# A change to a kernel

A Trainium2 kernel in Tile. Each change is traced through the code before it is run; then its result is given, and at the end why.

## The inputs

From the reference program:

~~~python
D_MODEL = 1024
BATCH = 1
SEQ = 512
DEPTH = 2
GRID_W = 64
CTX_LEN = 256
HEAD_DIM = 64
NA_HEADS = 8
NA_WIN_ROWS = 8
NA_WIN_COLS = 16
GQA_Q_HEADS = 8
GQA_KV_HEADS = 2
Q_BLOCK = 128
ROPE_THETA = 10000.0
ROPE_AXIS_DIM = HEAD_DIM // 2
NA_DIM = NA_HEADS * HEAD_DIM
GQA_Q_DIM = GQA_Q_HEADS * HEAD_DIM
GQA_KV_DIM = GQA_KV_HEADS * HEAD_DIM
ATT_SPLITS = (NA_DIM, 2 * NA_DIM, 3 * NA_DIM, 3 * NA_DIM + GQA_Q_DIM, 3 * NA_DIM + GQA_Q_DIM + GQA_KV_DIM)
ATT_IN = 3 * NA_DIM + GQA_Q_DIM + 2 * GQA_KV_DIM
RWKV_HEADS = 8
RWKV_HEAD = 64
RWKV_DIM = RWKV_HEADS * RWKV_HEAD
DECAY_LORA = 32
ICLR_LORA = 32
GATE_LORA = 96
RWKV_GN_EPS = 64e-5
RWKV_IN = 4 * RWKV_DIM
MLSTM_HEADS = 4
MLSTM_HEAD = 128
MLSTM_DIM = MLSTM_HEADS * MLSTM_HEAD
MLSTM_CHUNK = 64
MLSTM_IN = 4 * MLSTM_DIM + 4 * MLSTM_HEADS
REC_IN = RWKV_IN + MLSTM_IN
D_MIX = NA_DIM + GQA_Q_DIM
N_EXPERTS = 64
TOP_K = 6
EXPERT_FF = 256
SHARED_FF = 256
ROUTED_SCALE = 2.5
MOE_BLOCK = 128
N_REC_LAYERS = DEPTH // 2
~~~

The reference program's inputs, by name, type and shape:

~~~text
x: float32 [1, 512, 1024]
c: float32 [1, 1024]
ctx: float32 [1, 256, 1024]
c_ctx: float32 [1024]
ada_w: float32 [2, 1024, 6144]
ada_b: float32 [2, 6144]
ln_g: float32 [2, 2, 1024]
ln_b: float32 [2, 2, 1024]
mix_w_out: float32 [2, 1024, 1024]
att_w_in: float32 [1, 1024, 2304]
na_rpb: float32 [1, 8, 15, 31]
qk_gain: float32 [1, 2, 64]
rec_w_in: float32 [1, 1024, 4112]
rwkv_mu: float32 [1, 6, 512]
rwkv_w0: float32 [1, 2, 512]
rwkv_w1: float32 [1, 2, 512, 32]
rwkv_w2: float32 [1, 2, 32, 512]
rwkv_a0: float32 [1, 2, 512]
rwkv_a1: float32 [1, 2, 512, 32]
rwkv_a2: float32 [1, 2, 32, 512]
rwkv_g1: float32 [1, 512, 96]
rwkv_g2: float32 [1, 96, 512]
rwkv_kvec: float32 [1, 2, 512]
rwkv_rk: float32 [1, 8, 64]
rwkv_gn: float32 [1, 2, 512]
mlstm_gate_b: float32 [1, 4, 4]
mlstm_norm: float32 [1, 512]
moe_router: float32 [2, 1024, 64]
moe_bias: float32 [2, 64]
moe_w1: float32 [2, 64, 1024, 256]
moe_w3: float32 [2, 64, 1024, 256]
moe_w2: float32 [2, 64, 256, 1024]
shared_w1: float32 [2, 1024, 256]
shared_w3: float32 [2, 1024, 256]
shared_w2: float32 [2, 256, 1024]
~~~

## The kernel

This version passes the check below. Parts that the changes do not touch are left out, as marked.

~~~python
import math
from contextlib import ExitStack
import numpy as np
import concourse.bass as bass
import concourse.tile as tile
from concourse import mybir
F32 = mybir.dt.float32
F32R = mybir.dt.float32r
BF16 = mybir.dt.bfloat16
I32 = mybir.dt.int32
AF = mybir.ActivationFunctionType
OP = mybir.AluOpType
# ... lines 13 to 17 left out
NLAT = 512
NCTX = 256
NTOK = NLAT + NCTX
# ... lines 21 to 69 left out
    qb, kb = (0, 16, 48), (0, 8, 32)
# ... lines 71 to 174 left out
def weave(*parts):
    at = [[0, n, late[0] if late else 0.0, g] for g, n, *late in parts]
    while at:
        a = min(at, key=lambda a: a[2] + (1 - a[2]) * (a[0] + 0.5) / a[1])
        a[0] += 1
        if next(a[3], "end") == "end":
            at.remove(a)
class Kern:
# ... lines 183 to 195 left out
    def bank(self, shape=(128, 512), dtype=F32):
        return self.ps.tile(list(shape), dtype, name="pb", tag="pb", bufs=4)
# ... lines 198 to 225 left out
    def ada(self, layer, n, pool, bufs):
# ... lines 227 to 230 left out
        for a in range(2):
            for g in range(4):
                nc.tensor.matmul(p[32 * g:32 * g + 32], self.c32[:, 4 * a + g, :], w[:, 4 * a + g, :],
                                 start=a == 0, stop=a == 1, tile_position=(0, 32 * g))
# ... lines 235 to 240 left out
        nc.vector.tensor_tensor(out, pc, self.ada_b[:, layer, 2 * n:2 * n + 2, None].to_broadcast([128, 2, 2]),
# ... lines 242 to 246 left out
    def row(self, pool, cols, name, bufs=None):
        nc = self.nc
        out = pool.tile([128, D], F32, name=name, tag=name, bufs=bufs or 1)
        for h in range(2):
            p = self.bank()
            for q in range(4):
                nc.tensor.matmul(p[:, q * 128:(q + 1) * 128], cols[:, 4 * h + q:4 * h + q + 1].to_broadcast([128, 128]),
# ... lines 254 to 256 left out
    def attention(self, mT):
# ... lines 258 to 298 left out
        def stack_q(p, half):
            q = ap.tile([128, NTOK], F32R, name="qs", tag="qs", bufs=3)
            a, b = (HI, LO) if half == 0 else (LO, HI)
# ... lines 302 to 304 left out
        def stack_k(p, half, pool, bufs):
            k1 = pool.tile([128, NTOK], F32R, name="k1", tag="k1", bufs=bufs)
            k2 = pool.tile([128, NTOK], F32R, name="k2", tag="k2", bufs=bufs)
            a, b = (HI, LO) if half == 0 else (LO, HI)
# ... lines 309 to 327 left out
        def pv(po, pTs, v, cols, sums, pr):
# ... lines 329 to 331 left out
            for c in range(n):
                for s in range(2):
                    nc.tensor.matmul(po[s * 64:s * 64 + 64], v[c][:, cols[s]:cols[s] + 64], pTs[s][:, c, :],
                                     start=c == 0, stop=c == n - 1, tile_position=(0, 64 * s))
            for s in range(2):
                nc.tensor.matmul(pr[s * 64:s * 64 + 64], rs[:, s:s + 1].to_broadcast([128, 64]), self.k_ident,
                                 start=True, stop=True, tile_position=(0, 64 * s))
# ... lines 339 to 342 left out
        def ctx_queries(Q, K, v, cols, out):
            po, pR = self.bank((128, 256)), self.bank((128, 256))
            for b in range(2):
                qs = slice(NLAT + b * 128, NLAT + (b + 1) * 128)
                pTs, sums = [], small(2, "sum")
                for s in range(2):
# ... lines 349 to 353 left out
                    P = ap.tile([128, NTOK], F32, name="P", tag="P", bufs=3)
                    nc.scalar.activation(P[:, :256], S, AF.Exp, bias=nm, scale=0.125, accum_out=sums[:, s:s + 1])
                    pTs.append(transposed(P, 2))
                pv(po[:, b * 128:(b + 1) * 128], pTs, v, cols, sums, pR[:, b * 128:(b + 1) * 128])
            close_block(po, pR, out)
        bp = tc.alloc_tile_pool(name="gqa", bufs=1)
# ... lines 360 to 364 left out
        for a in range(2):
            nc.vector.tensor_tensor(rot[:, a, 0], rope[:, 0], gain[:, a, 0][:, None, :].to_broadcast([128, 4, 64]),
                                    op=OP.mult)
            nc.vector.tensor_tensor(rot[:, a, 1], rope[:, 1], gain[:, a, 1][:, None, :].to_broadcast([128, 4, 64]),
# ... lines 369 to 388 left out
        for t in range(6):
            n = qk[:, t]
            nc.vector.tensor_tensor(n, n, ss[:, t][:, :, None].to_broadcast([128, 10, 64]), op=OP.mult)
            for a, hs in ((0, slice(0, 8)), (1, slice(8, 10))):
                m = n[:, hs]
                w = [128, hs.stop - hs.start, 64]
                if t < 4:
# ... lines 396 to 398 left out
                    for e in range(2):
                        nc.gpsimd.tensor_tensor(t2[:, :, :, e], m2[:, :, :, 1 - e],
                                                rt[:, None, :, e].to_broadcast([128, w[1], 32]), op=OP.mult)
                    nc.vector.tensor_tensor(m, m, rot[:, a, 0, t][:, None, :].to_broadcast(w), op=OP.mult)
                    nc.vector.tensor_tensor(m, m, t2.rearrange("p h d e -> p h (d e)"), op=OP.add)
                else:
                    nc.vector.tensor_tensor(m, m, gain[:, a, 0][:, None, :].to_broadcast(w), op=OP.mult)
# ... lines 406 to 413 left out
        for g in range(4):
# ... lines 415 to 419 left out
            for b in range(4):
                pTs, sums = [], small(2, "sum")
                qs = slice(b * 128, (b + 1) * 128)
                for s in range(2):
# ... lines 424 to 429 left out
                    P = ap.tile([128, NTOK], F32, name="P", tag="P", bufs=3)
                    nc.scalar.activation(P, S, AF.Exp, bias=nm, scale=0.125, accum_out=sums[:, s:s + 1])
                    pTs.append(transposed(P, 6))
# ... lines 433 to 451 left out
        def vtiles(b):
            lat = {0: [va[:, 0], va[:, 1]], 1: [vs[:, 0], vs[:, 1]], 2: [vs[:, 1], vs[:, 2]],
                   3: [va[:, 2], va[:, 3]]}[b]
            return lat + [va[:, 4], va[:, 5]]
        for g in range(4):
# ... lines 457 to 469 left out
            for b in range(4):
                pTs, sums = [], small(2, "sum")
                qs = slice(b * 128, (b + 1) * 128)
                for s in range(2):
# ... lines 474 to 484 left out
                    P = ap.tile([128, NTOK], F32, name="P", tag="P", bufs=3)
                    ac = small(2, "ac")
                    nc.scalar.activation(P[:, 0:256], sl, AF.Exp, bias=nm, scale=1.0, accum_out=ac[:, 0:1])
                    nc.scalar.activation(P[:, 256:512], S[:, 256:512], AF.Exp, bias=nm, scale=0.125,
                                         accum_out=ac[:, 1:2])
                    nc.vector.tensor_tensor(sums[:, s:s + 1], ac[:, 0:1], ac[:, 1:2], op=OP.add)
                    pTs.append(transposed(P, 4))
# ... lines 492 to 508 left out
    def layer_tail(self, layer, mT, x_in, finish):
# ... lines 510 to 513 left out
        with ExitStack() as es:
# ... lines 515 to 530 left out
            rk = mo.tile([128, nt, NE], F32, name="rk")
            mask = mo.tile([128, nt, NE], BF16, name="mask")
            aux = mo.tile([128, nt, NE, 6], BF16, name="aux")
            nc.vector.tensor_copy(aux[:, :, :, 0:3], self.k_aux[:, :nt, None, :].to_broadcast([128, nt, NE, 3]))
# ... lines 535 to 735 left out
            for n, k in enumerate((0, 2)):
                nc.tensor.matmul(po[:, n], oc[:, k:k + 1].to_broadcast([128, 128]), self.k_ident, start=True, stop=True)
# ... lines 738 to 780 left out
        py = self.pair()
# ... lines 782 to 800 left out
    def scratch(self):
# ... lines 802 to 806 left out
        for n in range(2):
# ... lines 808 to 810 left out
            if n:
                nc.sync.dma_start(self.rows[n][NLAT:NTOK].rearrange("(a p) d -> p a d", p=128),
                                  z[:, None, :].to_broadcast([128, 2, D]))
            nc.sync.dma_start(self.acc[n].rearrange("(a p) d -> p a d", p=128),
                              z[:, None, :].to_broadcast([128, 7, D]))
        zp.release()
    def recurrent(self, x, new_mT):
        tc, nc, i = self.tc, self.nc, self.i
        with ExitStack() as es:
            bp = es.enter_context(tc.tile_pool(name="rec", bufs=1))
# ... lines 821 to 827 left out
            self.k_bsel = kc["bsel"]
# ... lines 829 to 832 left out
            self.c_kv, self.c_rk, self.c_gb = cols[:, 10:12], cols[:, 12], rc[:, 52:53]
# ... lines 834 to 838 left out
            R = {}
            R["r"] = bp.tile([128, 4, NLAT], F32, name="r")
            R["k"] = bp.tile([128, 4, NTOK], F32, name="k")
            R["v"] = bp.tile([128, 4, NTOK], F32, name="v")
            R["low"] = bp.tile([128, NTOK], F32, name="low")
            R["sg"] = bp.tile([96, NLAT], F32, name="sg")
            R["rn"] = bp.tile([128, 6, 8], F32, name="rn")
            nkv = bp.tile([128, 4], F32, name="nkv")
            nc.vector.tensor_scalar(nkv, self.c_kv[:, 0], -1.0, None, op0=OP.mult)
            with ExitStack() as es2:
                ml = es2.enter_context(tc.tile_pool(name="ml", bufs=1))
                with ExitStack() as es3:
                    M = self.rec_project(es3, x, ml, R, mu2)
# ... lines 852 to 856 left out
            self.rwkv(R, kv1, nkv, mT, Y)
        return mT
    def rec_project(self, es, x, ml, R, mu2):
# ... lines 860 to 923 left out
        for j in range(4):
            cur = shifted(12 + j, (CT, LT))
            for n in (3, 4, 5):
                z = tp.tile([128, NTOK], F32, name="z", tag="z", bufs=2)
                for sl in ((CT, LT) if n < 5 else (LT,)):
# ... lines 929 to 931 left out
                    else:
                        a = 64 * (n - 3)
                        for c0 in (0, 256, 512):
                            if sl.start <= c0 < sl.stop:
                                nc.tensor.matmul(pl[a:a + 64, c0:c0 + 256], lw[:, j, a:a + 64], z[:, c0:c0 + 256],
                                                 start=j == 0 and c0 != 256, stop=j == 3, tile_position=(0, a),
                                                 skip_group_check=True)
        nc.scalar.activation(R["low"][0:64], pl[0:64], AF.Tanh)
        nc.vector.tensor_copy(R["low"][64:128], pl[64:128])
        nc.scalar.activation(R["sg"], pg, AF.Sigmoid)
        ss = R["rn"]
        for j in range(4):
            cur = shifted(j, (LT,))
            mix(cur, 0, j, LT, R["r"][:, j])
        pss = self.bank((128, 6, 8))
        for j in range(4):
            cur = shifted(4 + j, (CT, LT))
            for sl in (CT, LT):
                mix(cur, 1, j, sl, R["k"][:, j, sl])
            sq = tp.tile([128, NTOK], F32, name="z", tag="z", bufs=2)
            nc.scalar.activation(sq, R["k"][:, j], AF.Square, scale=self.c_kv[:, 0, j:j + 1])
            for t in range(6):
                nc.tensor.matmul(pss[:, t, 2 * j:2 * j + 2], sq[:, t * 128:(t + 1) * 128], self.k_bsel,
# ... lines 955 to 958 left out
        for j in range(4):
            cur = shifted(8 + j, (CT, LT))
            for sl in (CT, LT):
                mix(cur, 2, j, sl, R["v"][:, j, sl])
# ... lines 963 to 972 left out
        for h in range(4):
            project(20 + h, lambda sl, p: self.copy(M["kT"][:, h, sl], p))
            for t0 in (0, 3):
                p = self.bank((128, 3, 128))
                for t in range(3):
                    nc.tensor.transpose(p[:, t], M["kT"][:, h, (t0 + t) * 128:(t0 + t + 1) * 128], self.k_ident)
                self.copy(M["kt"][:, t0:t0 + 3, h], p)
            vT = tp.tile([128, NTOK], F32, name="z", tag="z", bufs=2)
            project(24 + h, lambda sl, p: self.copy(vT[:, sl], p))
            for t0 in (0, 3):
                p = self.bank((128, 3, 128))
                for t in range(3):
                    nc.tensor.transpose(p[:, t], vT[:, (t0 + t) * 128:(t0 + t + 1) * 128], self.k_ident)
                self.copy(M["v"][:, t0:t0 + 3, h, 0:128], p)
# ... lines 987 to 992 left out
    def mlstm(self, tp, M):
# ... lines 994 to 1001 left out
        fr, lf, t0 = rows("fr"), rows("lf"), rows("t0")
        nc.vector.tensor_copy(fr, G[64:128])
        nc.scalar.activation(t0, fr, AF.Abs)
        nc.scalar.activation(t0, t0, AF.Exp, scale=-1.0)
        nc.scalar.activation(t0, t0, AF.Ln, bias=1.0, scale=1.0)
        nc.vector.scalar_tensor_tensor(lf, fr, 0.0, t0, op0=OP.min, op1=OP.subtract)
        reset = t0
# ... lines 1009 to 1036 left out
        ws, wi = rows("t0"), rows("b")
        nc.vector.tensor_tensor(c6(ws), c6(g), mend[:, :, None].to_broadcast([64, 6, 128]), op=OP.subtract)
        nc.scalar.activation(ws, ws, AF.Exp)
        nc.vector.tensor_tensor(c6(wi), mst[:, :, None].to_broadcast([64, 6, 128]), c6(Mx), op=OP.subtract)
# ... lines 1041 to 1050 left out
        for hd in range(8):
            r = 32 * (hd // 4) + hd % 4
            nc.tensor.matmul(pw[:, hd], self.k_ident[0:64, r:r + 1].to_broadcast([64, 128]), wc, start=True, stop=True)
# ... lines 1054 to 1057 left out
        for d in range(2):
            for h in range(4):
                r = 32 * d + h
                p = self.bank()
                nc.tensor.matmul(p, self.k_ident[0:64, r:r + 1].to_broadcast([64, 128]), Mx[:, NCTX:],
# ... lines 1063 to 1065 left out
        for n in range(6):
            for h in range(4):
                for d in range(2):
                    c, r, hd = order[d][n], 32 * d + h, 4 * d + h
                    if c >= 2:
                        lat = slice((c - 2) * 128, (c - 1) * 128)
                        e = tp.tile([128, 128], F32, name="me", tag="me", bufs=4)
                        nc.vector.scalar_tensor_tensor(e, nM[h, d][:, lat], C[:, 0, c, r:r + 1], neg[:, d],
# ... lines 1074 to 1076 left out
                        nc.tensor.matmul(ps, M["kT"][:, h, c * 128:(c + 1) * 128], M["qT"][:, h, lat],
# ... lines 1078 to 1081 left out
                        nc.tensor.matmul(pn[:, 1], M["qT"][:, h, lat], cn[h, d], start=True, stop=True)
# ... lines 1083 to 1087 left out
                        nc.vector.tensor_tensor(dn[:, 0:1], dn[:, 0:1], C[:, 3, c, r:r + 1], op=OP.max)
                        nc.vector.reciprocal(dn[:, 1:2], dn[:, 0:1])
                        hs = M["h"][:, c - 2, h]
                        if n <= 3:
                            nc.vector.tensor_scalar(hs, u[:, 0:128], dn[:, 1:2], None, op0=OP.mult)
                        else:
                            nc.vector.scalar_tensor_tensor(hs, u[:, 0:128], dn[:, 1:2], hs, op0=OP.mult, op1=OP.add)
                    if n == 5:
                        continue
                    wv = tp.tile([128, 129], F32, name="wv", tag="wv", bufs=4)
                    nc.scalar.activation(wv, M["v"][:, c, h], AF.Copy, scale=C[:, 1, c, r:r + 1])
                    pc = self.bank((128, 129))
                    nc.tensor.matmul(pc, M["kt"][:, c, h], wv, start=True, stop=True)
                    new = tp.tile([128, 129], F32, name="cn", tag=f"cn{h}{d}", bufs=2)
                    if n == 0:
                        nc.vector.tensor_copy(new, pc)
                    else:
                        nc.vector.scalar_tensor_tensor(new, cn[h, d], WC[:, hd, c:c + 1], pc, op0=OP.mult, op1=OP.add)
                    cn[h, d] = new
    def mlstm_out(self, tp, M, mT):
        nc = self.nc
        nr = tp.tile([128, 512], F32, name="nr")
        nc.sync.dma_start(nr, self.i["rec_norm"][0].partition_broadcast(128))
        H = M["h"]
        ss = tp.tile([128, 4, 4], F32, name="hs")
        for t in range(4):
            sq = tp.tile([128, 4, 128], F32, name="hq", tag="hq", bufs=2)
            nc.scalar.activation(sq, H[:, t], AF.Square)
            nc.vector.tensor_reduce(ss[:, t], sq, axis=AX.X, op=OP.add)
        nc.vector.tensor_scalar(ss, ss, 1.0 / 128, 1e-6, op0=OP.mult, op1=OP.add)
        nc.scalar.activation(ss, ss, AF.Sqrt)
        nc.vector.reciprocal(ss, ss)
        for t in range(4):
            nc.vector.tensor_tensor(H[:, t], H[:, t], ss[:, t, :, None].to_broadcast([128, 4, 128]), op=OP.mult)
            nc.gpsimd.tensor_tensor(H[:, t], H[:, t], nr.rearrange("p (h v) -> p h v", h=4), op=OP.mult)
            p = self.bank((128, 4, 128))
            for h in range(4):
                nc.tensor.transpose(p[:, h], H[:, t, h], self.k_ident)
            for h in range(4):
                dst = mT[:, 4 + h].rearrange("p (c r) -> p r c", r=8)[:, 2 * t:2 * t + 2]
                nc.vector.tensor_tensor(dst, p[:, h].rearrange("p (r c) -> p r c", r=2),
                                        M["so"][:, h, t * 128:(t + 1) * 128].rearrange("p (r c) -> p r c", r=2),
                                        op=OP.mult)
    def rwkv(self, R, kv1, nkv, mT, Y):
        tc, nc, i = self.tc, self.nc, self.i
        LAM = -math.exp(-0.5)
        mult, add = OP.mult, OP.add
        es = ExitStack()
        gp = es.enter_context(tc.tile_pool(name="rk", bufs=1))
        up = gp.tile([128, 512], F32, name="up")
        nc.sync.dma_start(up, i["rec_up"])
        g2 = gp.tile([96, 512], F32, name="g2")
        nc.sync.dma_start(g2, i["rec_g2"])
        gn = gp.tile([128, 2, 256], F32, name="gn")
        nc.sync.dma_start(gn, i["rec_gn"])
        reset = gp.tile([128, 512], F32, name="reset")
        nc.gpsimd.memset(reset, 1.0)
        nc.gpsimd.memset(reset[:, 0:512:64], 0.0)
        T0 = gp.tile([128, 2, 2, 8, 64], F32, name="T0")
        flatA = self.dr.tile([2 * 8 * 8192 + 4096], F32, name="dA")
        flatT = self.dr.tile([2 * 2 * 8 * 8192 + 4096], F32, name="dT")
        nc.gpsimd.memset(T0, 0.0)
        def square(f, n):
            return f[n * 65536:(n + 1) * 65536].rearrange("(m p t) -> p m t", m=8, p=128)
        def blocks(f, n, b):
            at = n * 65536 + b * 1040
            return f[at:at + 65536].rearrange("(m s t) -> m s t", m=16, s=64)[:, 0:16, 0:16]
        for o in range(2):
            nc.sync.dma_start(flatT[o * 131072:(o + 1) * 131072].rearrange("(n m p t) -> p n m t", n=2, m=8, p=128), T0[:, o])
        bon = gp.tile([128, 8, 4], F32, name="bon")
        order = (list(range(12)), [3, 2, 1, 0] + list(range(11, 3, -1)))
        half = (slice(0, 64), slice(64, 128))
        FA, FR = (half[0], half[1]), (half[1], half[0])
        def chunk0(g, d):
            return min(order[d][2 * g:2 * g + 2])
        def tmp(name, bufs=2, shape=(128, 4, 128)):
            return gp.tile(list(shape), F32, name=name, tag=name, bufs=bufs)
        def flat(v):
            return v.rearrange("p j t -> p (j t)")
        def par(v, s):
# ... lines 1168 to 1175 stand in the diff
            p = self.pair((128, 2, 4, 128))
            for j in range(4):
                for n in range(2):
                    rg = 64 * n + 32 * d
                    nc.tensor.matmul(p[:, n, j], up[rg:rg + 32, j * 128:(j + 1) * 128],
                                     R["low"][rg:rg + 32, t0:t0 + 128], start=True, stop=True,
                                     tile_position=(rg, 0))
            yield
            for n, (dst, bias) in enumerate(((sw, self.c_w0), (aa, self.c_a0))):
                for j in range(4):
                    nc.scalar.activation(dst[:, j], p[:, n, j], AF.Sigmoid, bias=bias[:, d, j:j + 1], scale=1.0)
            yield
            c = tmp("c", 1)
            rev = slice(None, None, 1 - 2 * d)
            seq = lambda v: flat(v)[:, rev]
            nc.vector.tensor_tensor_scan(out=seq(c), data0=reset, data1=seq(sw), initial=0.0, op0=mult, op1=add)
            ends = c[:, :, 63 * (1 - d):128:64]
            E1, E2, E3 = sw, tmp("E2", 1), None
            nc.gpsimd.tensor_tensor(E1, c, sw, op=OP.subtract)
            nc.scalar.activation(E1, E1, AF.Exp, scale=LAM)
            nc.scalar.activation(E2, c, AF.Exp, scale=-LAM)
            PL = tmp(f"PL{d}", 2, (128, 4, 2))
            nc.scalar.activation(PL, ends, AF.Exp, scale=LAM)
            if lat:
                E3 = tmp("E3", 1)
                nc.scalar.activation(E3, c, AF.Exp, scale=LAM)
            yield
            kk = tmp("kk", 1)
            nc.gpsimd.tensor_tensor(kk, R["k"][:, :, ts], nkv[:, :, None].to_broadcast([128, 4, 128]), op=mult)
            p = self.bank((128, 4, 128))
            for j in range(4):
                for s in range(2):
                    nc.tensor.matmul(p[half[s], j], R["rn"][:, t0 // 128, 2 * j + s:2 * j + s + 1].to_broadcast([128, 64]),
                                     self.k_ident, start=True, stop=True, tile_position=(0, 64 * s))
# ... lines 1210 to 1217 stand in the diff
                dst = par(ST[half[s]], s)
                nc.vector.tensor_tensor(dst[:, :, :, FA[s]], cj(E1, s), cj(kk, s), op=mult)
                if lat:
                    nc.gpsimd.tensor_tensor(dst[:, :, :, FR[s]], cj(E3, s), cj(R["r"][:, :, ls], s), op=mult)
            yield
            bb, ke = aa, tmp("ke", 1)
            for j in range(4):
                nc.scalar.activation(ke[:, j], aa[:, j], AF.Identity, bias=kv1[:, j:j + 1],
                                     scale=self.c_kv[:, 1, j:j + 1])
            nc.scalar.mul(bb, aa, -1.0)
            nc.gpsimd.tensor_tensor(bb, kk, bb, op=mult)
            nc.vector.tensor_tensor(ke, R["k"][:, :, ts], ke, op=mult)
            yield
            for s in range(2):
# ... lines 1232 to 1237 stand in the diff
                for j in range(4):
                    for s in range(2):
                        nc.tensor.matmul(p[:, s, j, cs[s]], BK[half[s], j, q], ST[half[s], q, 2 * j + s, cs[s]],
                                         start=True, stop=True, tile_position=(64 * s, 0))
                yield
                for s in range(2):
                    b, k = half[s], half[1 - s]
                    nc.scalar.copy(Aab[b, q], p[b, s, :, FA[s]])
                    mask = self.k_both[k, d, cs[s]]
                    nc.vector.tensor_tensor(par(ST[k], s)[:, q, :, cs[s]], p[k, s, :, cs[s]],
                                            mask[:, None].to_broadcast([64, 4, mask.shape[-1]]), op=mult)
                    if lat:
                        nc.scalar.copy(Arb[b, q], p[b, s, :, FR[s]])
                yield
            nc.sync.dma_start(square(flatA, d), Aab.rearrange("p c j t -> p (c j) t"))
            if lat:
                A8 = Arb.rearrange("p c j t -> p (c j) t")
                nc.gpsimd.tensor_tensor(A8, A8, self.k_incl[:, d, None].to_broadcast([128, 8, 64]), op=mult)
            A8 = Aab.rearrange("p c j t -> p (c j) t")
            nc.gpsimd.tensor_tensor(A8, A8, self.k_far[:, d, None].to_broadcast([128, 8, 64]), op=mult)
            nc.vector.tensor_tensor(BK, BK, PL[:, :, :, None].to_broadcast([128, 4, 2, 128]), op=mult)
            yield
            for q in range(2):
                p = self.bank((128, 4, 128))
                for j in range(4):
                    nc.tensor.transpose(p[:, j], BK[:, j, q], self.k_ident)
# ... lines 1264 to 1272 stand in the diff
                        for s in range(2):
                            nc.tensor.matmul(pb[half[1 - s], q, j:j + 1], q2[:, j, 64 * q:64 * q + 64],
                                             self.k_bsel[:, s:s + 1], start=True, stop=True,
                                             tile_position=(0, 64 * (1 - s)))
                cb = t0 // 64 - 4
                if g <= 3:
# ... lines 1279 to 1285 stand in the diff
                for n in range(4):
                    nc.sync.dma_start(Ab[64 * d + 16 * n:64 * d + 16 * n + 16], blocks(flatA, d, n))
            As = tmp("As", 1, (128, 16, 16))
            nc.vector.tensor_copy(As[0:64], Ab[0:64].rearrange("p s t -> p t s"))
            nc.vector.tensor_copy(As[64:128], Ab[64:128])
            Tb = tmp("Tb", 1, (128, 2, 16, 16))
            T = Tb[:, 0]
            nc.vector.memset(T, 0.0)
            nc.vector.memset(T.rearrange("p a b -> p (a b)")[:, 0:256:17], 1.0)
            for n in range(1, 16):
                pr = tmp("pr", 1, (128, 15, 16))[:, :n, :n]
                nc.vector.tensor_tensor(pr, T[:, 0:n, 0:n].rearrange("p m c -> p c m"),
                                        As[:, n, 0:n][:, None, :].to_broadcast([128, n, n]), op=mult)
                nc.vector.tensor_reduce(T[:, n, 0:n], pr, axis=AX.X, op=add)
                if n % 4 == 0:
                    yield
            nc.vector.tensor_copy(Tb[:, 1], T.rearrange("p a b -> p b a"))
            for d in range(2):
                for o in range(2):
                    for n in range(4):
                        nc.sync.dma_start(blocks(flatT, 2 * o + d, n), Tb[64 * d + 16 * n:64 * d + 16 * n + 16, o ^ d])
                for o in range(2):
                    nc.sync.dma_start(T0[:, o, d], square(flatT, 2 * o + d))
        def merge(g, d, P):
            Nm = P["A"].rearrange("p c j t -> p (c j) t")
            def prod(l, r):
                p = self.bank((128, 8, 64))
                for m in range(8):
                    for s in range(2):
                        nc.tensor.matmul(p[half[s], m], l[half[s], m], r[half[s], m], start=True, stop=True,
                                         tile_position=(64 * s, 64 * s))
                return p
            Q, W1, W2 = tmp("Q", 1, (128, 8, 64)), tmp("W1", 1, (128, 8, 64)), tmp("W2", 1, (128, 8, 64))
            nc.scalar.copy(Q, prod(Nm, T0[:, 0, d]))
            yield
            nc.vector.tensor_tensor(W1, prod(Q, T0[:, 1, d]), T0[:, 1, d], op=add)
            yield
            nc.scalar.copy(W2, prod(Q, W1))
            yield
            P["TT"] = TT = tmp(f"TT{d}", 2, (128, 8, 64))
            nc.vector.tensor_tensor(TT, prod(Q, W2), W1, op=add)
        state = [None, None]
        def vpar(V, s):
            return V.rearrange("p (j e) v -> p j e v", e=2)[:, :, s]
        def values(n, d):
            c = order[d][n]
            V = tmp(f"V{d}", 2, (128, 8, 64))
            p = self.bank((128, 4, 128))
            for j in range(4):
                nc.tensor.transpose(p[0:64, j], R["v"][:, j, 64 * c:64 * c + 64], self.k_ident)
            for s in range(2):
                self.copy(vpar(V, s)[half[1 - s]], p[0:64, :, half[s]])
            return V
        Vn = [None, None]
        def step(n, d, P, Pn):
            c = order[d][n]
            q = c - chunk0(n // 2, d)
            lat = c >= 4
            if n == 0:
                Vn[d] = values(n, d)
                for s in range(2):
                    nc.gpsimd.memset(vpar(Vn[d], s)[half[s]], 0.0)
            V = Vn[d]
            if n < 11:
                Vn[d] = values(n + 1, d)
            ST, BT, TT = P["ST"], P["BT"], P["TT"]
            px = self.bank((128, 8, 64))
            for h in range(8):
                s = h % 2
                if lat:
                    nc.tensor.matmul(px[:, h], ST[:, q, h], V[:, h], start=h == 0, stop=False, skip_group_check=True)
                else:
                    nc.tensor.matmul(px[half[s], h], ST[:, q, h, FA[s]], V[:, h], start=True, stop=True,
                                     tile_position=(0, 64 * s))
            yield
            pxp = px.rearrange("p (j e) v -> p j e v", e=2)
            X = tmp(f"X{d}", 1, (128, 4, 64))
            for s in range(2):
                self.copy(X[half[s]], pxp[half[s], :, s])
            pu = self.bank((128, 4, 64))
            for j in range(4):
                for s in range(2):
                    nc.tensor.matmul(pu[half[s], j], TT[half[s], 4 * q + j], X[half[s], j], start=True, stop=True,
                                     tile_position=(64 * s, 64 * s))
            yield
            for s in range(2):
                self.copy(vpar(V, s)[half[s]], pu[half[s]])
            if n < 11:
                ps = self.bank((128, 4, 64))
                for j in range(4):
                    for s in range(2):
                        nc.tensor.matmul(ps[half[s], j], BT[:, q, j, half[s]], V[:, 2 * j + s], start=True, stop=True,
                                         tile_position=(0, 64 * s))
                yield
                S = tmp(f"S{d}", 1, (128, 4, 64))
                if n == 0:
                    nc.vector.tensor_copy(S, ps)
                else:
                    nc.vector.tensor_tensor(S, state[d], ps, op=add)
                cn = order[d][n + 1]
                for s in range(2):
                    self.copy(vpar(Vn[d], s)[half[s]], S[half[s]])
                qn = cn - chunk0((n + 1) // 2, d)
                PS = tmp(f"PS{d}", 2, (128, 4, 64))
                nc.vector.tensor_tensor(PS, S, Pn["PL"][:, :, qn:qn + 1].to_broadcast([128, 4, 64]), op=mult)
                state[d] = PS
                yield
            if lat:
                for j in range(4):
                    for s in range(2):
                        nc.tensor.matmul(px[half[1 - s], 2 * j + s], P["R"][half[s], q, j], V[half[s], 2 * j + s],
                                         start=False, stop=True, tile_position=(64 * s, 64 * (1 - s)),
                                         skip_group_check=True)
                y = Y[:, c - 4]
                for s in range(2):
                    o = half[1 - s]
                    if n <= 7:
                        self.copy(y[o], pxp[o, :, s])
                    else:
                        nc.vector.tensor_tensor(y[o], y[o], pxp[o, :, s], op=add)
                yield
            if n >= 8:
                yield from out(c - 4, V)
        def out(c, V):
            y = Y[:, c]
            lt = slice(64 * c, 64 * c + 64)
            b4 = lambda v: v[:, :, None].to_broadcast([128, 4, 64])
            gr = gn.rearrange("p a (j v) -> p a j v", j=4)
            pg = self.bank((128, 256))
            for s in range(2):
                o = half[1 - s]
                nc.tensor.matmul(pg[o], R["sg"][:, lt], g2[:, 256 * s:256 * s + 256], start=True, stop=True,
                                 tile_position=(0, 64 * (1 - s)))
            st = tmp("st", 2, (128, 4, 4))
            mu, var = st[:, 0], st[:, 1]
            nc.vector.tensor_reduce(mu, y, axis=AX.X, op=add)
            nc.vector.tensor_scalar(mu, mu, 1.0 / 64, None, op0=mult)
            nc.vector.tensor_tensor(y, y, b4(mu), op=OP.subtract)
            yield
            sq = tmp("sq", 1, (128, 4, 64))
            nc.gpsimd.tensor_tensor(sq, y, y, op=mult)
            nc.vector.tensor_reduce(var, sq, axis=AX.X, op=add)
            nc.vector.tensor_scalar(var, var, 1.0 / 64, 64e-5, op0=mult, op1=add)
            nc.scalar.activation(var, var, AF.Sqrt)
            nc.vector.reciprocal(var, var)
            yield
            nc.vector.tensor_tensor(y, y, b4(var), op=mult)
            nc.gpsimd.tensor_tensor(y, y, gr[:, 0], op=mult)
            nc.gpsimd.tensor_tensor(y, y, gr[:, 1], op=add)
            for s in range(2):
                o = half[1 - s]
                nc.vector.tensor_tensor(sq[o], vpar(V, s)[o], bon[o, c, :, None].to_broadcast([64, 4, 64]), op=mult)
            yield
            nc.vector.tensor_tensor(y, y, sq, op=add)
            nc.vector.tensor_tensor(y, y, pg.rearrange("p (j v) -> p j v", j=4), op=mult)
            for s in range(2):
                o = half[1 - s]
                pt = self.bank((128, 2, 64))
                for k in range(2):
                    nc.tensor.transpose(pt[:, k], y[o, 2 * k:2 * k + 2].rearrange("p j v -> p (j v)"),
                                        self.k_ident[o, o])
                self.copy(mT[:, 2 * s:2 * s + 2].rearrange("p k (c r) -> p k r c", r=8)[:, :, c], pt)
            yield
        P = {(g, d): {} for g in range(8) for d in range(2)}
        def run(g, d):
            for n in (2 * g, 2 * g + 1):
                yield from step(n, d, P[g, d], P[(n + 1) // 2, d])
        def then(*parts):
            for p in parts:
# ... lines 1455 to 1470 stand in the diff
    with ExitStack() as es:
        k = Kern(tc, ins, out, es)
        k.big = es.enter_context(tc.tile_pool(name="big", bufs=1))
        k.silu_c()
        k.scratch()
        xs = k.dr.tile([NLAT, D], F32, name="xs")
        mT = k.big.tile([128, KT, NTOK], F32, name="mT", tag="big")
        k.attention(mT)
        def rows_of(src):
            def x_in(pool, t, c):
                x = pool.tile([128, 256], F32, name="x_in", tag="x_in", bufs=2)
                nc.sync.dma_start(x, src[t * 128:(t + 1) * 128, c])
                return x
            return x_in
        def keep(t, x):
            if t < 4:
                nc.sync.dma_start(xs[t * 128:(t + 1) * 128], x)
        x = k.layer_tail(0, mT, rows_of(ins["x_tok"]), keep)
        def new_mT():
            b = k.big.tile([128, 6144], F32, name="mT", tag="big")
            return (b[:, :4096].rearrange("p (a b) -> p a b", a=KT),
                    b[:, 4096:].rearrange("p (a b c) -> p a b c", a=8, b=4))
        mT = k.recurrent(x, new_mT)
        grid = out[0].rearrange("(r c) d -> c r d", c=64)
        def store(t, x):
            nc.sync.dma_start(grid[16 * t:16 * t + 16], x)
        k.layer_tail(1, mT, rows_of(xs), store)
def kernel(**inputs):
    import concourse.bacc as _bacc
    from concourse.bass_utils import run_bass_kernel_spmd as _run
    nc = _bacc.Bacc("TRN2", target_bir_lowering=False, num_devices=1)
    arrays, args = {}, {}
    for name, a in layouts(inputs).items():
        arrays[f"in_{name}_dram"] = a
        args[name] = nc.dram_tensor(f"in_{name}_dram", a.shape, mybir.dt.from_np(a.dtype), kind="ExternalInput").ap()
    out = nc.dram_tensor("out_0_dram", (1, NLAT, D), F32, kind="ExternalOutput").ap()
    with tile.TileContext(nc) as tc:
        body(tc, args, out)
    r = _run(nc, [arrays], core_ids=[0])
    return r.results[0]["out_0_dram"]
~~~

## The check

Each version is built for the chip and then run in the instruction-level simulator with its race detector on. The run must end, and the outputs must be finite and agree with the reference within bounds. A version can fail by a data race, a semaphore race, a deadlock, NaN or inf, wrong values, a read of memory that it has not written, or a refusal by the build. The simulator fills memory that was never written with NaN and refuses most reads of bytes that still belong to an earlier tile. Tile gives a tile its slot at its first write; tiles of one tag take their slots in the order in which the code first writes them, while other ready work may be reordered; a deadlock over slots is found when the kernel is built.

## Change 1, to the kernel above

~~~diff
--- before.py
+++ after.py
@@ -1168,8 +1168,6 @@
             return v.rearrange("p c (j e) t -> p c j e t", e=2)[:, :, :, s]
         def prep(g, d, P):
             lat = g >= 2
-            Aab = tmp("Aab", 4, (128, 2, 4, 64))
-            Arb = tmp("Arb", 4, (128, 2, 4, 64)) if lat else None
             t0 = 64 * chunk0(g, d)
             ts, ls = slice(t0, t0 + 128), slice(t0 - NCTX, t0 - NCTX + 128)
             sw, aa = tmp("sw", 2), tmp("aa", 2)
@@ -1210,8 +1208,7 @@
             nc.vector.tensor_tensor(kk, kk, p, op=mult)
             yield
             ST = tmp(f"ST{d}", 2, (128, 2, 8, 128))
-            BK = tmp("BK", 1, (128, 4, 2, 128))
-            BT = tmp(f"BT{d}", 2, (128, 2, 4, 128))
+            BK = tmp("BK", 2, (128, 4, 2, 128))
             cj = lambda v, s: v[half[s]].rearrange("p j (c t) -> p c j t", c=2)
             jc = lambda v, s: v[half[s]].rearrange("p j (c t) -> p j c t", c=2)
             for s in range(2):
@@ -1232,6 +1229,19 @@
                 nc.vector.tensor_tensor(BK[half[s], :, :, FR[s]], jc(ke, s), jc(E2, s), op=mult)
                 nc.vector.tensor_tensor(BK[half[s], :, :, FA[s]], jc(bb, s), jc(E2, s), op=mult)
             yield
+            q2 = None
+            if lat:
+                q2 = tmp("q2", 1)
+                nc.gpsimd.tensor_tensor(q2, ke, R["r"][:, :, ls], op=mult)
+                nc.gpsimd.tensor_tensor(q2, q2, self.c_rk[:, :, None].to_broadcast([128, 4, 128]), op=mult)
+            P.update(ST=ST, BK=BK, PL=PL, q2=q2)
+        def pairs(g, d, P):
+            lat = g >= 2
+            t0 = 64 * chunk0(g, d)
+            ST, BK, PL, q2 = P["ST"], P["BK"], P["PL"], P["q2"]
+            Aab = tmp("Aab", 4, (128, 2, 4, 64))
+            Arb = tmp("Arb", 4, (128, 2, 4, 64)) if lat else None
+            BT = tmp(f"BT{d}", 2, (128, 2, 4, 128))
             cs = [slice(0, 128) if lat else FA[s] for s in range(2)]
             for q in range(2):
                 p = self.pair((128, 2, 4, 128))
@@ -1264,9 +1274,6 @@
                 nc.scalar.copy(BT[:, q], p)
                 yield
             if lat:
-                q2 = tmp("E3", 1)
-                nc.gpsimd.tensor_tensor(q2, ke, R["r"][:, :, ls], op=mult)
-                nc.gpsimd.tensor_tensor(q2, q2, self.c_rk[:, :, None].to_broadcast([128, 4, 128]), op=mult)
                 pb = self.bank((128, 2, 4))
                 for q in range(2):
                     for j in range(4):
@@ -1279,7 +1286,7 @@
                     nc.vector.tensor_copy(bon[:, cb:cb + 2], pb)
                 else:
                     nc.vector.tensor_tensor(bon[:, cb:cb + 2], bon[:, cb:cb + 2], pb, op=add)
-            P.update(ST=ST, BT=BT, PL=PL, A=Aab, R=Arb)
+            P.update(BT=BT, A=Aab, R=Arb)
         def invert(g):
             Ab = tmp("Ab", 1, (128, 16, 16))
             for d in range(2):
@@ -1455,16 +1462,18 @@
                 yield from p
         def part(f, g, d, n, late=0.0):
             return (f(g, d, P[g, d]), n, late) if g < 6 else (iter(()), 1, 0)
-        weave(part(prep, 0, 0, 14))
-        weave(part(prep, 0, 1, 14))
-        weave((invert(0), 5, 0.2), part(prep, 1, 0, 14))
-        weave(part(prep, 1, 1, 14), (then(merge(0, 0, P[0, 0]), run(0, 0)), 13, 0.4), part(merge, 0, 1, 4, 0.7))
+        weave(part(prep, 0, 0, 8))
+        weave(part(pairs, 0, 0, 7), part(prep, 0, 1, 8))
+        weave(part(pairs, 0, 1, 7), part(prep, 1, 0, 8))
+        weave((invert(0), 5, 0.2), part(pairs, 1, 0, 7), part(prep, 1, 1, 8))
+        weave(part(pairs, 1, 1, 7), part(prep, 2, 0, 8), (then(merge(0, 0, P[0, 0]), run(0, 0)), 13, 0.4),
+              part(merge, 0, 1, 4, 0.7))
         for g in range(6):
-            weave((run(g, 1), 12 + 8 * (g >= 4), 0.0), part(prep, g + 2, 0, 14),
+            weave((run(g, 1), 12 + 8 * (g >= 4), 0.0), part(pairs, g + 2, 0, 7), part(prep, g + 2, 1, 8),
                   *([(invert(g + 1), 5, 0.3)] if g < 5 else []))
             if g < 5:
-                weave(part(prep, g + 2, 1, 14), (then(merge(g + 1, 0, P[g + 1, 0]), run(g + 1, 0)), 15, 0.4),
-                      part(merge, g + 1, 1, 4, 0.7))
+                weave(part(pairs, g + 2, 1, 7), part(prep, g + 3, 0, 8),
+                      (then(merge(g + 1, 0, P[g + 1, 0]), run(g + 1, 0)), 15, 0.4), part(merge, g + 1, 1, 4, 0.7))
         es.close()
 def body(tc, ins, out):
     nc = tc.nc
~~~

### Trace

1. Hunks in order.
 - `prep` loses the allocations of `Aab` and `Arb` (tags of 4 slots).
 - `BK` goes from 1 slot to 2. `BT` leaves `prep`.
 - A new tail of `prep` writes `q2` under its own tag `q2` (1 slot; it used tag `E3` before) and publishes `ST`, `BK`, `PL`, `q2` in `P`. A new generator `pairs` takes these, allocates `Aab`, `Arb`, `BT`, and runs the old second half on `pair` and `bank` PSUM.
 - The `q2` lines leave the lat branch.
 - `P.update(BT=BT, A=Aab, R=Arb)` replaces the old update.
 - The `weave` calls run `pairs` beside the next `prep`, so ST and PL of group g+2 or g+3 are written earlier.

2. Are names and keys defined in time? `pairs` uses g, d, P, `t0`, `lat`, `cs`, and closure helpers; `ke` and `ls` are used only in `prep`. prep(0,0) is drained before pairs(0,0), and weave drains every part. run(0,0) at n=1 reads `P[1,0]["PL"]`; prep(1,0) ended two weaves before. In the loop, run(g+1,0) at its second step reads PL of (g+2,0), written in the previous iteration. run(5,1) at n=11 skips `Pn`. Every key precedes its read.

3. flatA in DRAM: can pairs(g+2,0) overwrite block d=0 before invert(g+1) reads it? The write `nc.sync.dma_start(square(flatA, d), ...)` lies in segment 4 of `pairs`, key 4.5/7 = 0.64. invert issues all its reads before its first yield, key 0.3 + 0.7*0.1 = 0.37. The early weave gives 0.28 against 0.64. The reads are traced first, so Tile's tracked dependency is write after read. The d=1 half is written in the following weave.

4. `ST{d}` has 2 slots. In the first weave of trip g, prep(g+2,1) first writes ST1(g+2), which needs the slot of ST1(g), and run(g,1) in that same weave still reads it (`nc.tensor.matmul(px[:, h], ST[:, q, h], ...)`). Is there a cycle? The ST1(g+2) write waits for run(g,1). run(g,1) needs V, TT, BT, PL and banks in code order. Banks between are the kk bank of prep(g+2,1), which frees at `tensor_tensor(kk, kk, p)`, and those of pairs(g+2,0), which depend on ST0(g+2), hence on run(g,0) of the earlier weave. None depends on ST1(g+2). It stalls without a ring.

5. Second weave, same question: ST0(g+3) waits for run(g+1,0), and PL0(g+3) waits for its first step's `Pn["PL"]` read. In the next weave only pairs(g+3,0) consumes these. The last weave before the loop, prep(2,0) against run(0,0), has the same shape; in the last trips `part` returns an empty iterator at g >= 6. The waits go to work of older groups only.

6. `q2` has one slot. prep(g+2,1) writes its q2 in segment 7, key 7.5/8 = 0.94; pairs(g+2,0) reads the old q2 in its tail, key 7.5/7 = 1.07. The new write therefore waits for matmuls traced later. Those need BK-independent data and a `pb` bank, nothing from the new q2. `ke` stays held meanwhile, and only the next prep wants it. `BK` at 2 slots: BK(g+3,0) wants BK(g+2,0), whose pairs ended one weave earlier. `BT`, `Aab`, `Arb` reuse slots of group g after its merge or run. No ring appears.

7. `bon`: copy for g <= 3 and add later. Chunks 8 and 9 come from pairs(3,1) (copy, trip 1) and pairs(4,0) (add, trip 2); run(4,0) reads in trip 3. Order holds, and the operands of the moved q2 lines are the ones used before, all in SBUF on GpSimd.

8. Space. Growth is one BK slot, 4*2*128*4 = 4096 B, plus q2, 2048 B: 6144 B per partition. No removed tag pays for it, since `E3` remains. The total is large, so it is added in bytes.
 - up, g2, gn, reset: 8192. T0: 8192. bon: 128. Sum 16512.
 - sw, aa: 8192. c, E2, E3, kk, ke: 10240. PL: 128. Sum 35072.
 - ST 2 tags x 2 x 8192 = 32768. BK 8192. BT 16384. Sum 92416.
 - q2 2048. Aab 8192. Arb 8192. Sum 110848.
 - Ab 1024, As 1024, Tb 2048, pr 960. Q, W1, W2 6144. Sum 122048.
 - TT 8192, V 8192, X 2048, S 2048, PS 4096, st 128, sq 1024. Sum 147776.

9. Pools open at the same time. "rec": r 8192, k 12288, v 12288, low 3072, sg 2048, rn 192, nkv 16, together 38096. "big": one 6144-element F32 slot, 24576. The running total is 147776 + 38096 + 24576 = 210448 B. The Trainium skill's SBUF page gives 224 KiB active less 16 KiB of descriptor scratch, about 208 KiB. That leaves about 2,400 B; before the change it was about 8,500 B.

10. Do the constants fit in about 2,400 B? Their allocations are left out, but their indexing sets floors. `k_ident` is 128 wide, 512 B in F32. `k_both` [2,128] is 1024 B; `k_incl` and `k_far` [2,64] are 512 B each. `cols` reaches index 12 with 4 columns: 208 B. `rc` reaches column 52: 212 B. `c32` [8,32] is 1024 B, and `ada_b` 384 B. Together, `cols` being a view of `rc`, 4180 B in F32, some 1,800 B too many. With the masks and c32 in bf16 the floor is still 512+512+256+256+212+512+384 = 2644 B, still over. `k_incl` cannot be a plain column view of `k_both`, because FA and FR swap columns between partition halves. Where each constant's pool lives is not printed, so this rests on their being resident.

11. Weighing. Ordering, keys and slot waits hold on every schedule examined. The space sum does not: about 210448 B of printed tiles plus at least some 2.5 to 4 KiB of constants passes about 212,800 B, met while the kernel is built, before any run. The forecast is that the build refuses the version for lack of SBUF space. If the constants are smaller than their indexing suggests, the riskiest access is the ST1(g+2) write, which step 4 leaves as a mere stall.

Verdict before the run: the build refuses it (chance of passing: 30 in 100).

### Result

The version was refused by the build.

~~~text
ValueError: Not enough space for pool "rk" with 144.3125 kb per partition, max_allocated=0 in MemoryType.SB. There was 139.625 kb per partition left
  Pool allocated at kernel.py:1136
  line 1517, in kernel: body(tc, args, out)
  line 1480, in body: with ExitStack() as es:
~~~

## Trying a fix

Steps 8 to 10 found it: step 8's 147776 B is pool "rk" at 144.3125 kb; the message leaves 139.625 kb, 142976 B. The repair must shed 4800 B. Single `sw` and `aa` slots plus a shared `Ab`/`pr` slot shed 5056 B, preserving `BK` and `q2`.

~~~diff
--- before.py
+++ after.py
@@ -1171,5 +1171,5 @@
             t0 = 64 * chunk0(g, d)
             ts, ls = slice(t0, t0 + 128), slice(t0 - NCTX, t0 - NCTX + 128)
-            sw, aa = tmp("sw", 2), tmp("aa", 2)
+            sw, aa = tmp("sw", 1), tmp("aa", 1)
             p = self.pair((128, 2, 4, 128))
             for j in range(4):
@@ -1301,5 +1301,5 @@
             nc.vector.memset(T.rearrange("p a b -> p (a b)")[:, 0:256:17], 1.0)
             for n in range(1, 16):
-                pr = tmp("pr", 1, (128, 15, 16))[:, :n, :n]
+                pr = tmp("Ab", 1, (128, 15, 16))[:, :n, :n]
                 nc.vector.tensor_tensor(pr, T[:, 0:n, 0:n].rearrange("p m c -> p c m"),
                                         As[:, n, 0:n][:, None, :].to_broadcast([128, n, n]), op=mult)
~~~

The pool falls to 142720 B, 256 B under the room left. `Ab` is dead once `As` is copied, so `pr` may follow it. No two `prep` parts share a weave; the next `sw` and `aa` wait only for earlier `ST` and `BK` writes, while holding one `pair` tile. Those waits point backwards. The remaining risk is a slot ring or race that the space error hid; the build should probably pass. Chance of passing: 76 in 100.

The patched version passed the check.

The run confirms that 142720 B fits in the 142976 B left, and that the patched version, not run on a chip, builds without a slot deadlock and passes the simulator. The patch cures the fault for the check. It gives up double buffering of `sw` and `aa`, so less of one `prep` can overlap the next; the split into `pairs`, two `BK` slots and the `q2` tag stay. One `BK` slot with the `Ab`/`pr` sharing would also fit by count, untested. The hunks were not tested singly.

## Why change 1 failed

The rule comes from the message: a pool must fit in what its memory has left when it is allocated. Slots are summed per tag, each sized to its largest tile and multiplied by `bufs`, so moving `Aab`, `Arb` and `BT` into `pairs` changes nothing. Before the change, one `BK` slot and the sharing of `E3` kept the pool at 141632 B, with 1344 B to spare; the change added 6144 B.

On a chip. The build refuses this version, so no program exists and nothing reaches a chip.

The trace in hindsight. Step 8 decided it, and its sum holds to the byte.

Step 10 rested on pools left out and on a guess that the constants are resident. With step 9's limit of about 208 KiB, the message puts everything outside "rk" at about 69,900 B, against 62672 B counted, so about 7,200 B of other space is taken where the trace needed more than about 2,400 B. Its lower floor of 2644 B was thin but on the right side.

The refused version never ran, so steps 3 to 7 went untested there. The patched version keeps the `ST`, `BK`, `q2` and `bon` lines and their weaves, and it passed, with fewer slots for `sw` and `aa` and a shared one for `Ab` and `pr`.

To carry over. When a change adds a slot or a tag, as the split of a generator did here, add up every tag times its slots in bytes and compare the sum with what is left, since an extra `bufs` or a new tag in place of a shared one can exceed a margin as small as 1344 B.
